# A change to a kernel

A Trainium2 kernel in raw Bass. Each change is traced through the code before it is run; then its result is given, and at the end why.

## The inputs

From the reference program:

~~~python
D_MODEL = 2048
BATCH = 1
SEQ = 256
DEPTH = 2
MEM_LEN = 256
HEAD_DIM = 128
N_MIX_HEADS = 12
N_MEM_HEADS = 4
MIX_WIDTH = N_MIX_HEADS * HEAD_DIM
MEM_WIDTH = N_MEM_HEADS * HEAD_DIM
CAT_WIDTH = MIX_WIDTH + MEM_WIDTH
Q_LORA = 512
KV_LORA = 512
QK_NOPE = 128
QK_ROPE = 64
V_HEAD = HEAD_DIM
ROPE_THETA = 10000.0
Q_BLOCK = 128
MLA_MIX_IN = Q_LORA + KV_LORA + QK_ROPE
MLA_IN = MLA_MIX_IN + MEM_WIDTH
CONV_WIDTH = 4
CHUNK = 64
GDN_MIX_IN = 4 * MIX_WIDTH + 2 * N_MIX_HEADS
GDN_IN = GDN_MIX_IN + MEM_WIDTH
D_FF = 4 * D_MODEL
ALPHA = (2 * DEPTH) ** 0.25
BETA_INIT = (8 * DEPTH) ** -0.25
N_MLA = (DEPTH + 1) // 2
N_GDN = DEPTH // 2
LN_EPS = 1e-5
RMS_EPS = 1e-6
kernel_name = "hybrid_mla_gdn_deepnorm_memory"
_drawn_inputs = setup_inputs
def setup_inputs(seed: int = 0) -> dict:
    key = jax.random.key(seed)
    ks = jax.random.split(key, 24)
    f32 = jnp.float32
    nrm = lambda k, shape, scale: jax.random.normal(k, shape, f32) * scale
    gain = lambda k, shape: 1.0 + 0.02 * jax.random.normal(k, shape, f32)
    offset = jax.random.randint(ks[2], (BATCH, 1), 0, 1024, dtype=jnp.int32)
    positions = (offset + jnp.arange(SEQ, dtype=jnp.int32)[None, :]).astype(jnp.int32)
    dt = jnp.exp(jax.random.uniform(ks[11], (N_GDN, N_MIX_HEADS), f32, np.log(1e-3), np.log(1e-1)))
    return {
        "x": jax.random.normal(ks[0], (BATCH, SEQ, D_MODEL), f32),
        "mem": jax.random.normal(ks[1], (BATCH, MEM_LEN, D_MODEL), f32),
        "positions": positions,
        "mla_w_in": nrm(ks[3], (N_MLA, D_MODEL, MLA_IN), D_MODEL ** -0.5),
        "mla_q_norm": gain(ks[4], (N_MLA, Q_LORA)),
        "mla_w_uq": nrm(ks[5], (N_MLA, Q_LORA, N_MIX_HEADS * (QK_NOPE + QK_ROPE)), Q_LORA ** -0.5),
        "mla_kv_norm": gain(ks[6], (N_MLA, KV_LORA)),
        "mla_w_ukv": nrm(ks[7], (N_MLA, KV_LORA, N_MIX_HEADS * (QK_NOPE + V_HEAD)), KV_LORA ** -0.5),
        "gdn_w_in": nrm(ks[8], (N_GDN, D_MODEL, GDN_IN), D_MODEL ** -0.5),
        "gdn_conv": nrm(ks[9], (N_GDN, CONV_WIDTH, 3 * MIX_WIDTH), CONV_WIDTH ** -0.5),
        "gdn_a_log": jnp.log(jax.random.uniform(ks[10], (N_GDN, N_MIX_HEADS), f32, 1.0, 16.0)),
        "gdn_dt_bias": dt + jnp.log(-jnp.expm1(-dt)),
        "gdn_o_norm": gain(ks[12], (N_GDN, HEAD_DIM)),
        "mem_w_kv": nrm(ks[13], (DEPTH, D_MODEL, 2 * MEM_WIDTH), D_MODEL ** -0.5),
        "w_out": nrm(ks[14], (DEPTH, CAT_WIDTH, D_MODEL), CAT_WIDTH ** -0.5 * BETA_INIT),
        "ln1_g": gain(ks[15], (DEPTH, D_MODEL)),
        "ln1_b": nrm(ks[16], (DEPTH, D_MODEL), 0.02),
        "mlp_w1": nrm(ks[17], (DEPTH, D_MODEL, D_FF), D_MODEL ** -0.5),
        "mlp_w2": nrm(ks[18], (DEPTH, D_FF, D_MODEL), D_FF ** -0.5 * BETA_INIT),
        "ln2_g": gain(ks[19], (DEPTH, D_MODEL)),
        "ln2_b": nrm(ks[20], (DEPTH, D_MODEL), 0.02),
    }
def setup_inputs(seed=0):
    import zlib
    import numpy as np
    out = dict(_drawn_inputs(seed))
    spreads = {}
    factors = {'mla_q_norm': 8.0,
     'mla_kv_norm': 8.0,
     'gdn_o_norm': 29.021,
     'mem': 3.629,
     'mem_w_kv': 3.543}
    for name, (base, spread) in spreads.items():
        noise = np.random.default_rng([zlib.crc32(name.encode()), seed]).standard_normal(out[name].shape)
        drawn = base * np.exp(spread * noise) if base else spread * noise
        out[name] = __import__('jax').numpy.asarray(drawn.astype(out[name].dtype))
    for name, factor in factors.items():
        out[name] = (out[name] * factor).astype(out[name].dtype)
    return out
~~~

## The kernel

This version passes the check below. Parts that the changes do not touch are left out, as marked.

~~~python
from contextlib import ExitStack
import numpy as np
import concourse.bass as bass
from concourse import mybir
F32 = mybir.dt.float32
F32R = mybir.dt.float32r
BF16 = mybir.dt.bfloat16
I32 = mybir.dt.int32
ACT = mybir.ActivationFunctionType
ALU = mybir.AluOpType
AX = mybir.AxisListType
P = 128
D = 2048
S = 256
TT = S // P
KT = D // P
NH = 12
NM = 4
MIXW = NH * P
LORA = 512
ROPE = 64
# ... lines 22 to 33 left out
CK = 2
CN = 512
PANEL = KT // CK
GROUPS = FF // D
UP = D // CN
GCH = 2 * UP * PANEL
# ... lines 40 to 42 left out
NC = S // CHUNK
# ... lines 44 to 49 left out
STAGES = [
    ("memk0", 1, PANEL), ("memv0", 1, PANEL), ("cq", 1, PANEL), ("ckv", 1, PANEL), ("kr", 1, 1),
    ("qm0", 1, PANEL), ("qrope", 2, 2), ("qnope", 3, 2), ("knope", 3, 2), ("v", 3, 2),
    ("out0", UP, PANEL), ("mlp0", 2 * UP * GROUPS, PANEL),
    ("memk1", 1, PANEL), ("memv1", 1, PANEL), ("ab", 1, 1),
    *[(f"{n}{g}", 1, PANEL) for g in range(HG) for n in "qkvz"],
    ("qm1", 1, PANEL), ("out1", UP, PANEL), ("mlp1", 2 * UP * GROUPS, PANEL),
# ... lines 57 to 60 left out
    at, n = {}, 0
    for name, k in stages:
        at[name] = n
        n += k
    return at, n
# ... lines 66 to 71 stand in the diff
    pass
def place(nc):
    b = Buffers()
    base = 16640
    end = 229344
    def at(name, shape, dt, offset):
        size = int(np.prod(shape[1:])) * (2 if dt == BF16 else 4)
        assert offset + size <= end, name
        buffer = nc.alloc_sbuf_tensor_at(name, shape, dt, offset=offset)
        return buffer, offset + (size + 31) // 32 * 32
    b.raw, o = at("raw", [P, NRAW, CK, CN], F32, base)
    b.whi, o = at("whi", [P, NSPLIT, CK, CN], F32R, o)
    b.wlo, o = at("wlo", [P, NSPLIT, CK, CN], F32R, o)
    x_region = o
    b.xh, o = at("xh", [P, KT, S], F32R, o)
    b.xl, o = at("xl", [P, KT, S], F32R, o)
    h_region = o
    b.hh, o = at("hh", [P, KT, S], F32R, o)
    b.hl, o = at("hl", [P, KT, S], F32R, o)
# ... lines 91 to 93 left out
    b.causal, o = at("causal", [P, TT, S], BF16, o)
# ... lines 95 to 104 left out
    b.xf, o = at("xf", [P, 2, 2 * S], F32, o)
    b.km, o = at("km", [P, NM, S], F32, o)
# ... lines 107 to 131 left out
    b.kb, o = at("kb", quad, F32, o)
# ... lines 133 to 143 left out
    b.orow = b.kb
    b.tg = b.nt
    b.aq = b.dt
    b.cv, r = at("cv", [P, GH, S], F32, h_region + 12 * S * 4)
    b.th, r = at("th", [P, GH, S], F32, h_region + KT * S * 4 + 12 * S * 4)
    b.ch, o = at("ch", [P, 8, S], F32R, stage)
# ... lines 150 to 156 stand in the diff
    b.ang, o = at("ang", [P, TT, HR], F32, o)
    b.turns, o = at("turns", [P, 2, TT, HR], F32, o)
    b.arg, o = at("arg", [P, 2, TT, HR], F32, o)
    b.trig, o = at("trig", [P, 2, TT, HR], F32, o)
# ... lines 161 to 165 left out
    b.krow, r = at("krow", [P, TT, ROPE], F32, r)
    b.krot, r = at("krot", [P, TT, 2, ROPE], F32, r)
    b.rtmp, r = at("rtmp", [P, 4, NH // 2 * HR * 2], F32, r)
    b.vrows, r = at("vrows", [P, TT, MIXW], F32, x_region)
    b.qrrow, r = at("qrrow", [P, TT, NH, ROPE], F32, r)
    b.qrt, r = at("qrt", [P, NH // 2, S], F32, r)
    b.prob, r = at("prob", [P, 2, TT, S], F32, r)
    b.probt, r = at("probt", [P, 2, 2 * S], F32, r)
    assert r <= h_region
    b.relu, o = at("relu", [P, 2, UP * S], F32, stage)
# ... lines 176 to 178 left out
class Semaphores:
    def __init__(self, signal):
# ... lines 181 to 186 left out
        self.chunk_used = signal("chunk_used")
# ... lines 188 to 203 left out
        self.z_ready = signal("z_ready")
# ... lines 205 to 217 left out
        self.c_rs = signal("c_rs")
        self.c_norm = signal("c_norm")
        self.kr_rows = signal("kr_rows")
        self.trig_set = signal("trig_set")
# ... lines 222 to 227 stand in the diff
        self.ab_rows = signal("ab_rows")
        self.g_raw = signal("g_raw")
        self.e_raw = signal("e_raw")
        self.l_raw = signal("l_raw")
# ... lines 232 to 296 left out
        self.o_lo = signal("o_lo")
        self.raw_ready = [self.raw_ready0, self.raw_ready1, self.raw_ready2, self.raw_ready3]
def build(nc, x, mem, positions_, mla_w_in, mla_q_norm, mla_w_uq, mla_kv_norm, mla_w_ukv, gdn_w_in, gdn_conv,
          gdn_a_log, gdn_dt_bias, gdn_o_norm, mem_w_kv, w_out, ln1_g, ln1_b, mlp_w1, mlp_w2, ln2_g, ln2_b, out):
    with ExitStack() as ctx:
        b = place(nc)
        sem = Semaphores(lambda name: ctx.enter_context(nc.semaphore(name)))
        panel_ps = [ctx.enter_context(nc.psum_tensor(f"panel{i}", [P, 2, 512], F32)) for i in range(2)]
        turn_ps = [ctx.enter_context(nc.psum_tensor(f"turn{i}", [P, 512], F32)) for i in range(2)]
        pt_ps = ctx.enter_context(nc.psum_tensor("pt", [P, 512], F32))
# ... lines 307 to 316 left out
        def _(sp):
            def load(c, src, off=0):
                slot = c % NRAW
                if c >= NRAW:
                    sp.wait_ge(sem.lo_ready, off + (c - NRAW + 1))
                inc = 32 // len(src)
                for dst, s in src:
                    sp.dma_start(dst(slot), s).then_inc(sem.raw_ready[slot], inc)
            def whole(w, kt, cols):
                return [(lambda slot: b.raw[:, slot],
                         w[kt * P:(kt + CK) * P, cols].rearrange("(t p) n -> p t n", p=P))]
            def panel(c0, w, n0, chunks=PANEL):
                for ci in range(chunks):
                    load(c0 + ci, whole(w, ci * CK, slice(n0, n0 + CN)))
            def heads_of(w, kt, width, h0, nh, lo, hi):
                out_ = []
                for k in range(CK):
                    src = w[(kt + k) * P:(kt + k + 1) * P, :].rearrange("p (h c) -> p h c", c=width)[:, h0:h0 + nh, lo:hi]
                    n = nh * (hi - lo)
                    out_.append((lambda slot, k=k, n=n, c=hi - lo:
# ... lines 337 to 341 left out
            def mlp(l, name):
                c0 = CHUNK_AT[name]
                with sp.Fori(0, GROUPS) as g:
                    for u in range(UP):
                        for ci in range(PANEL):
                            load(c0 + u * PANEL + ci,
                                 [(lambda slot: b.raw[:, slot],
                                   mlp_w1[l, ci * CK * P:(ci + 1) * CK * P, bass.ds(g * D + u * CN, CN)]
                                   .rearrange("(t p) n -> p t n", p=P))], g * GCH)
                    for u in range(UP):
                        for ci in range(PANEL):
                            load(c0 + (UP + u) * PANEL + ci,
                                 [(lambda slot: b.raw[:, slot],
                                   mlp_w2[l, bass.ds(g * D + ci * CK * P, CK * P), u * CN:(u + 1) * CN]
                                   .rearrange("(t p) n -> p t n", p=P))], g * GCH)
            panel(CHUNK_AT["memk0"], mem_w_kv[0], 0)
            panel(CHUNK_AT["memv0"], mem_w_kv[0], CN)
            panel(CHUNK_AT["cq"], mla_w_in[0], 0)
            panel(CHUNK_AT["ckv"], mla_w_in[0], LORA)
            load(CHUNK_AT["kr"], [(lambda slot: b.raw[:, slot].rearrange("p t (k c) -> p (t k) c", c=ROPE),
                                   mla_w_in[0, :, 2 * LORA:2 * LORA + ROPE].rearrange("(t p) n -> p t n", p=P))])
            panel(CHUNK_AT["qm0"], mla_w_in[0], 2 * LORA + ROPE)
            for name, w, width, nh, lo, hi in (("qrope", mla_w_uq, QKD, 6, P, QKD), ("qnope", mla_w_uq, QKD, 4, 0, P),
                                               ("knope", mla_w_ukv, 2 * P, 4, 0, P), ("v", mla_w_ukv, 2 * P, 4, P, 2 * P)):
# ... lines 366 to 377 stand in the diff
            panel(CHUNK_AT["memk1"], mem_w_kv[1], 0)
            panel(CHUNK_AT["memv1"], mem_w_kv[1], CN)
            load(CHUNK_AT["ab"], [(lambda slot: b.raw[:, slot].rearrange("p t (k c) -> p (t k) c", c=ROPE),
                                   gdn_w_in[0, :, GDN_AB:GDN_AB + ROPE].rearrange("(t p) n -> p t n", p=P))])
            for g in range(HG):
                for i, n in enumerate("qkvz"):
                    panel(CHUNK_AT[f"{n}{g}"], gdn_w_in[0], i * MIXW + g * CN)
            panel(CHUNK_AT["qm1"], gdn_w_in[0], GDN_QM)
            for u in range(UP):
                if u == 2:
                    sp.wait_ge(sem.o_lo, NH + 2 * NM)
                    gain_rows(ln1_g[1:2, :], ln1_b[1:2, :])
                panel(CHUNK_AT["out1"] + u * PANEL, w_out[1], u * CN)
            mlp(1, "mlp1")
            sp.wait_ge(sem.z_ready, 4)
            gain_rows(ln2_g[1:2, :], ln2_b[1:2, :])
            for j in range(4):
                for t in range(TT):
                    sp.wait_ge(sem.fin, 2 * j + t + 1)
                    c = slice(j * CN, (j + 1) * CN)
# ... lines 398 to 400 left out
        def _(pe):
            def panel_t(p, c0, chunks, ah, al, ready, off=0, poff=0, part=None):
                ps = panel_ps[p % 2]
                first, after = part or (0, chunks)
                if p >= 2 and first == 0:
                    pe.wait_ge(sem.panel_free, poff + (p - 1))
                for ci in range(first, after):
                    c = c0 + ci
                    slot = c % NSPLIT
                    pe.wait_ge(sem.lo_ready, off + (c + 1))
                    ready(ci)
                    for j in range(4):
                        o = ps[:, j // 2, (j % 2) * S:(j % 2 + 1) * S]
                        cols = slice(j * P, (j + 1) * P)
                        for k in range(CK):
                            kt = ci * CK + k
                            start = ci == 0 and k == 0 and j % 2 == 0
                            stop = ci == chunks - 1 and k == CK - 1
                            nc.tensor.matmul(o, b.whi[:, slot, k, cols], ah[:, kt, :], start=start, stop=False,
                                             skip_group_check=True)
                            nc.tensor.matmul(o, b.whi[:, slot, k, cols], al[:, kt, :], start=False, stop=False,
                                             skip_group_check=True)
# ... lines 423 to 435 stand in the diff
                    hi = b.whi[:, slot].rearrange("p t (k c) -> p (t k) c", c=CN * CK // ck)
                    lo = b.wlo[:, slot].rearrange("p t (k c) -> p (t k) c", c=CN * CK // ck)
                    for t in range(TT):
                        for k in range(ck):
                            kt = ci * ck + k
                            toks = slice(t * P, (t + 1) * P)
                            start = ci == 0 and k == 0
                            stop = ci == chunks - 1 and k == ck - 1
                            nc.tensor.matmul(ps[:, t, 0:n], ah[:, kt, toks], hi[:, k, 0:n], start=start, stop=False)
                            nc.tensor.matmul(ps[:, t, 0:n], ah[:, kt, toks], lo[:, k, 0:n], start=False, stop=False)
                            last = nc.tensor.matmul(ps[:, t, 0:n], al[:, kt, toks], hi[:, k, 0:n], start=False,
                                                    stop=stop)
                    last.then_inc(sem.chunk_used, 1)
# ... lines 449 to 457 left out
            def after_turn(name, per=CK):
                return lambda ci: pe.wait_ge(sem.turn_lo, TURN_AT[name] + (ci + 1) * per // 2)
# ... lines 460 to 466 left out
            for k in range(PANEL):
                panel_t(PANEL_AT["memk0"], CHUNK_AT["memk0"], PANEL, b.hh, b.hl, after_turn("mem0"), part=(k, k + 1))
# ... lines 469 to 486 left out
            for t in range(TT):
                last = nc.tensor.transpose(pt_ps[:, t * P:(t + 1) * P],
                                           b.krot[:, t].rearrange("p a c -> p (a c)"), b.ident[:, :])
            last.then_inc(sem.rot_t, 1)
            for i in range(2):
                panel_r(PANEL_AT["qrope"] + i, CHUNK_AT["qrope"] + 2 * i, 2, b.ch, b.cl, after_turn("cq"), n=6 * ROPE)
            for i in range(3):
                panel_t(PANEL_AT["qnope"] + i, CHUNK_AT["qnope"] + 2 * i, 2, b.ch, b.cl, after_turn("cq"))
            for i in range(3):
                panel_t(PANEL_AT["knope"] + i, CHUNK_AT["knope"] + 2 * i, 2, b.ch[:, 4:8, :], b.cl[:, 4:8, :],
                        after_turn("ckv"))
            for i in range(3):
                panel_r(PANEL_AT["v"] + i, CHUNK_AT["v"] + 2 * i, 2, b.ch[:, 4:8, :], b.cl[:, 4:8, :],
                        after_turn("ckv"))
            pe.wait_ge(sem.rot_done, 3)
            for g in range(3):
                pe.wait_ge(sem.rot_out, g + 1)
                for i in range(2):
                    for t in range(TT):
                        pair = 2 * g + i
                        last = nc.tensor.transpose(
                            pt_ps[:, (i * TT + t) * P:(i * TT + t + 1) * P],
                            b.qrrow[:, t, 2 * pair:2 * pair + 2, :].rearrange("p a c -> p (a c)"), b.ident[:, :])
                last.then_inc(sem.rot_t, 1)
            def scores(n, causal, q, k, rope):
                ps = turn_ps[n % 2]
                if n >= 2:
                    pe.wait_ge(sem.exp_done, n - 1)
                if causal:
                    nc.tensor.matmul(ps[:, :], b.identb[:, :], b.causal[:, :, :].rearrange("p t s -> p (t s)"),
                                     start=True, stop=False, skip_group_check=True)
                for t in range(TT):
                    toks = slice(t * P, (t + 1) * P)
                    nk = P * (t + 1) if causal else S
# ... lines 521 to 530 stand in the diff
            def turn_probs(n):
                pe.wait_ge(sem.norm_done, n + 1)
                if n >= 1:
                    pe.wait_ge(sem.pt_out, n)
                for i, (kb, t) in enumerate(key_blocks(n)):
                    last = nc.tensor.transpose(pt_ps[:, i * P:(i + 1) * P],
                                               b.prob[:, n % 2, t, kb * P:(kb + 1) * P], b.ident[:, :])
                last.then_inc(sem.pt_done, 1)
            def values(n, v):
                pe.wait_ge(sem.pt_out, n + 1)
                if n >= 1:
                    pe.wait_ge(sem.o_lo, n)
                blocks = key_blocks(n)
                for kb in range(TT):
                    tiles = [t for k, t in blocks if k == kb]
                    i = blocks.index((kb, tiles[0])) * P
# ... lines 547 to 557 stand in the diff
                        values(n0 + i - 3, heads[i - 3]["v"])
# ... lines 559 to 571 stand in the diff
                    turn(TURN_AT[name] + k, b.z, 2 * k)
            def mlp(l, name, turned, k0):
                p0, c0 = PANEL_AT[name], CHUNK_AT[name]
                for k in range(PANEL // 2):
                    norm_turns(turned, k0, 2 * k, 2 * k + 2)
                    panel_t(p0, c0, PANEL, b.xh, b.xl, after_turn(turned), part=(k, k + 1))
# ... lines 578 to 580 left out
            def mlp_group(l, name, turned, g, done=0):
                p0, c0 = PANEL_AT[name], CHUNK_AT[name]
                off, poff = g * GCH, g * 2 * UP
                for u in range(UP):
                    panel_t(p0 + u, c0 + u * PANEL, PANEL, b.xh, b.xl, after_turn(turned), off, poff,
                            part=(done if u == 0 else 0, PANEL))
                for u in range(UP):
                    panel_r(p0 + UP + u, c0 + (UP + u) * PANEL, PANEL, b.hh, b.hl,
                            lambda ci: pe.wait_ge(sem.hid_lo, g * UP + (GROUPS * UP * l + ci * CK // UP + 1)),
                            off=off, poff=poff)
            mlp(0, "mlp0", "ln1_0", 0)
            pe.wait_ge(sem.mem_in, 32)
            for k in range(PANEL // 2):
                for i in (2 * k, 2 * k + 1):
                    turn(TURN_AT["mem1"] + i, b.mrow, 2 * i)
                panel_t(PANEL_AT["memk1"], CHUNK_AT["memk1"], PANEL, b.hh, b.hl, after_turn("mem1"), part=(k, k + 1))
            panel_t(PANEL_AT["memk1"], CHUNK_AT["memk1"], PANEL, b.hh, b.hl, after_turn("mem1"), part=(PANEL // 2, PANEL))
            for k in range(PANEL // 2):
                panel_r(PANEL_AT["memv1"], CHUNK_AT["memv1"], PANEL, b.hh, b.hl, after_turn("mem1"), part=(k, k + 1))
                norm_turns("ln2_0", 8, 2 * k, 2 * k + 2)
            panel_r(PANEL_AT["memv1"], CHUNK_AT["memv1"], PANEL, b.hh, b.hl, after_turn("mem1"), part=(PANEL // 2, PANEL))
            panel_r(PANEL_AT["ab"], CHUNK_AT["ab"], 1, b.xh, b.xl, after_turn("ln2_0", KT), n=ROPE, ck=KT)
            side_ps = [pt_ps, o_ps]
            def conv_turns(g, i):
                p = PANEL_AT[f"q{g}"] + i
# ... lines 606 to 617 left out
            def beside(g, i0, n=1):
                for i in range(i0, i0 + n):
                    if i < PANEL:
                        panel_r(PANEL_AT[f"z{g}"], CHUNK_AT[f"z{g}"], PANEL, b.xh, b.xl, after_turn("ln2_0"),
                                part=(i, i + 1))
# ... lines 623 to 625 left out
            def gdn(g):
# ... lines 627 to 637 left out
                for t in tiles:
# ... lines 639 to 641 left out
                    each(lambda h, o, s_: nc.tensor.transpose(o, b.kb[:, t, h, :], b.ident[:, :]), side_ps[t], sem.p_kbt)
# ... lines 643 to 659 left out
                for t in tiles:
                    pe.wait_ge(sem.d_diff, n0 + t + 1)
                    each(lambda h, o, s_: nc.tensor.matmul(o, b.kt[:, t, h, :], b.kbt[:, t, h, :], start=s_, stop=True,
                                                           skip_group_check=True), side_ps[t], sem.p_l)
                for t in tiles:
                    pe.wait_ge(sem.a_qdt, n0 + t + 1)
                    each(lambda h, o, s_: nc.tensor.matmul(o, b.kt[:, t, h, :], b.qt[:, t, h, :], start=s_, stop=True,
                                                           skip_group_check=True), turn_ps[t], sem.p_aq)
# ... lines 668 to 694 left out
                for t in tiles:
                    pe.wait_ge(sem.d_xt, (g + 1) * LEVELS * TT - TT + t + 1)
                    pe.wait_ge(sem.kd_set, g + 1)
                    each(lambda h, o, s_: nc.tensor.matmul(o, b.kb[:, t, h, :], b.xt[:, t, h, :], start=s_, stop=True,
                                                           skip_group_check=True), turn_ps[t], sem.p_w)
                    each(lambda h, o, s_: nc.tensor.matmul(o, b.xt[:, t, h, :], b.vr[:, t, h, :], start=s_, stop=True,
                                                           skip_group_check=True), side_ps[t], sem.p_u)
# ... lines 702 to 704 left out
                for j in range(NC):
# ... lines 706 to 709 left out
                    if j:
                        pe.wait_ge(sem.d_s, g * (NC - 1) + j)
                        each(lambda h, o, s_: nc.tensor.matmul(o[r, :], b.wt[:, t, h, r], state[:, h, :], start=s_,
                                                               stop=True, skip_group_check=True), turn_ps[0], sem.p_vn)
# ... lines 714 to 718 left out
                    if j < NC - 1:
                        each(lambda h, o, s_: nc.tensor.matmul(o, b.kr[r, t, h, :], b.vn[r, 0, h, :], start=s_, stop=True,
                                                               skip_group_check=True), turn_ps[1], sem.p_ds)
                    each(lambda h, o, s_: nc.tensor.matmul(o[r, :], b.aq[r, t, h, r], b.vn[r, 0, h, :],
                                                           start=j == 0 and s_, stop=True, skip_group_check=True),
# ... lines 724 to 736 left out
            nc.tensor.matmul(turn_ps[0][:, 32:32 + TT * NH], b.blk[:, :], glog, start=False, stop=True,
                             skip_group_check=True)
            for j in range(NC):
                c = CHUNK * (j % 2)
                last = nc.tensor.matmul(turn_ps[1][:, j * NH:(j + 1) * NH], b.blk[:, c:c + 1].to_broadcast((P, P)),
                                        b.glog[:, j // 2, :], start=j == 0, stop=True, skip_group_check=True)
            last.then_inc(sem.p_gc, 1)
            turned_panel("q0", 2, PANEL)
            for g in range(HG):
# ... lines 746 to 748 left out
                    turned_panel(name, 3 if g and i == 1 else 0, place)
                    conv_turns(g, i - 1)
                    turned_panel(name, place, PANEL)
# ... lines 752 to 760 stand in the diff
        def _(act):
            def split(c, off=0):
                slot = c % NRAW
                uses = chunk_uses(slot, c)
                act.wait_ge(sem.raw_ready[slot], off * (32 // NRAW) + 32 * uses)
                if c >= NSPLIT:
                    act.wait_ge(sem.chunk_used, off + (c - NSPLIT + 1))
                nc.scalar.activation(b.whi[:, c % NSPLIT], b.raw[:, slot], ACT.Copy).then_inc(sem.hi_ready, 1)
            fed = [0]
            def feed(k):
                for _ in range(k):
                    if fed[0] < CHUNKS:
                        split(fed[0])
                        fed[0] += 1
            def panel_end(name, i=0, off=0):
                chunks = {n: c for n, _, c in STAGES}[name]
                c = CHUNK_AT[name] + (i + 1) * chunks
                act.wait_ge(sem.chunk_used, off + c)
            def banks(name, i=0):
                return panel_ps[(PANEL_AT[name] + i) % 2]
            def split_turn(g, dst, kt):
                act.wait_ge(sem.turn_f, g + 1)
                nc.scalar.activation(dst[:, kt:kt + 2, :].rearrange("p k s -> p (k s)"), b.xf[:, g % 2, :],
                                     ACT.Copy).then_inc(sem.turn_hi, 1)
            def take_t(name, i, dst, h0, scale):
                panel_end(name, i)
                for j in range(2):
                    last = nc.scalar.activation(dst[:, h0 + 2 * j:h0 + 2 * j + 2, :].rearrange("p k s -> p (k s)"),
                                                banks(name, i)[:, j, :], ACT.Copy, scale=scale)
# ... lines 790 to 806 left out
            for k in range(8):
                if k % 2 == 0:
                    feed(1)
                split_turn(TURN_AT["mem0"] + k, b.hh, 2 * k)
# ... lines 811 to 819 left out
            for t in range(TT):
                last = nc.scalar.activation(b.vm[:, t, :], banks("memv0")[:, t, :], ACT.Copy)
            last.then_inc(sem.panel_free, 1)
            for name, dst in (("cq", b.cqrow), ("ckv", b.ckvrow)):
                feed(PANEL)
                panel_end(name)
                for t in range(TT):
                    last = nc.scalar.activation(dst[:, t, :], banks(name)[:, t, :], ACT.Copy)
# ... lines 828 to 832 left out
            for t in range(TT):
                last = nc.scalar.activation(b.krow[:, t, :], banks("kr")[:, t, 0:ROPE], ACT.Copy)
            last.then_inc(sem.panel_free, 1)
            feed(PANEL)
            take_t("qm0", 0, b.qm, 0, scale_mem)
# ... lines 838 to 844 stand in the diff
                for t in range(TT):
                    last = nc.scalar.activation(b.qrrow[:, t, 6 * i:6 * i + 6, :].rearrange("p h c -> p (h c)"),
                                                banks("qrope", i)[:, t, 0:6 * ROPE], ACT.Copy, scale=scale_mla)
                last.then_inc(sem.panel_free, 1)
            for i in range(3):
                feed(2)
                take_t("qnope", i, b.qn, 4 * i, scale_mla)
            for i in range(3):
                feed(2)
                take_t("knope", i, b.kn, 4 * i, 1.0)
            for i in range(3):
                feed(2)
                panel_end("v", i)
                for t in range(TT):
                    last = nc.scalar.activation(b.vrows[:, t, i * CN:(i + 1) * CN], banks("v", i)[:, t, :], ACT.Copy)
                last.then_inc(sem.panel_free, 1)
            for g in range(3):
                act.wait_ge(sem.rot_t, g + 2)
                nc.scalar.activation(b.qrt[:, 2 * g:2 * g + 2, :].rearrange("p k s -> p (k s)"), pt_ps[:, :],
                                     ACT.Copy).then_inc(sem.rot_out, 1)
            def exps(n):
# ... lines 866 to 868 left out
                for t in range(TT):
                    last = nc.scalar.activation(b.prob[:, n % 2, t, :], turn_ps[n % 2][:, t * S:(t + 1) * S], ACT.Exp,
                                                bias=b.mx[:, n % 2, t:t + 1], accum_out=b.sums[:, n % 2, t:t + 1])
                last.then_inc(sem.exp_done, 1)
            def probs_out(n):
                act.wait_ge(sem.pt_done, n + 1)
                if n >= 2:
                    act.wait_ge(sem.o_done, n - 1)
                width = 2 * S if n >= NH else 2 * S - P
                nc.scalar.activation(b.probt[:, n % 2, 0:width], pt_ps[:, 0:width], ACT.Copy).then_inc(sem.pt_out, 1)
# ... lines 879 to 885 stand in the diff
                    if i < n0 + n:
# ... lines 887 to 894 stand in the diff
                    c = slice(j * CN, (j + 1) * CN)
                    nc.scalar.activation(b.z[:, t, c], b.z[:, t, c], ACT.Identity, bias=b.nmr[:, t:t + 1],
                                         scale=b.rs[:, t:t + 1]).then_inc(sem.ln_n, 1)
# ... lines 898 to 905 left out
            def mlp_group(l, name, g, last_group=False):
                c0, off = CHUNK_AT[name], g * GCH
                for u in range(2 * UP):
                    splits = PANEL - NSPLIT if last_group and u == 2 * UP - 1 else PANEL
                    for j in range(splits if u >= UP else PANEL - 1):
                        split(c0 + NSPLIT + u * PANEL + j, off)
                    if u >= UP:
                        continue
                    panel_end(name, u, off)
# ... lines 915 to 917 left out
                    for j in range(2):
                        last = nc.scalar.activation(b.relu[:, u % 2, j * CN:(j + 1) * CN], banks(name, u)[:, j, :],
                                                    ACT.Relu)
                    last.then_inc(sem.panel_free, 1)
                    split(c0 + NSPLIT + u * PANEL + PANEL - 1, off)
                    act.wait_ge(sem.sq_done, g * UP + (m + 1))
                    nc.scalar.activation(b.hh[:, 4 * u:4 * u + 4, :].rearrange("p k s -> p (k s)"),
                                         b.relu[:, u % 2, :], ACT.Copy).then_inc(sem.hid_hi, 1)
# ... lines 926 to 933 left out
            act.wait_ge(sem.chunk_used, CHUNK_AT["memk1"])
# ... lines 935 to 989 left out
            def z_rows(g):
# ... lines 991 to 996 left out
                act.wait_ge(sem.panel_free, PANEL_AT[f"z{g}"] + 1)
# ... lines 998 to 1003 left out
            def gdn(g):
# ... lines 1005 to 1036 left out
                for j in range(NC):
                    if j:
                        feed(1)
                    r = slice(CHUNK * (j % 2), CHUNK * (j % 2 + 1))
                    act.wait_ge(sem.p_o, g * NC + j + 1)
                    nc.scalar.activation(b.orow[r, j // 2].rearrange("p h c -> p (h c)"), side_ps[j // 2][r, :],
                                         ACT.Copy).then_inc(sem.a_o, 1)
                feed(1)
                for k in range(2):
                    split_turn(TURN_AT[f"gdn{g}"] + k, b.hh, g * GH + 2 * k)
            feed(PANEL)
            act.wait_ge(sem.z_ready, 3)
            for g in range(HG):
# ... lines 1050 to 1055 left out
                conv(g, 1)
                feed(PANEL // 2 + 1)
                rows_out(g, 1)
                feed(PANEL // 2 - 1)
# ... lines 1060 to 1067 stand in the diff
                norm_block(3, j)
        @block.vector
        def _(dve):
# ... lines 1071 to 1075 left out
            def split(c, off=0):
                dve.wait_ge(sem.hi_ready, off + (c + 1))
# ... lines 1078 to 1080 left out
            def feed(k):
                for _ in range(k):
                    if fed[0] < CHUNKS:
                        split(fed[0])
                        fed[0] += 1
            def turn_out(g, kt, gain=None, bias=None):
# ... lines 1087 to 1092 left out
                for i in range(2):
                    c = slice(i * S, (i + 1) * S)
# ... lines 1095 to 1142 left out
            def row_norm(i, name, row):
                dve.wait_ge(sem.panel_free, PANEL_AT[name] + 1)
# ... lines 1145 to 1172 left out
                                                   b.rinv[:, n % 2, t:t + 1], None, ALU.mult)
                last.then_inc(sem.norm_done, 1)
            def head_lo(n):
                dve.wait_ge(sem.o_hi, n + 1)
# ... lines 1177 to 1183 stand in the diff
                    if n0 <= i - 1 < n0 + n:
# ... lines 1185 to 1193 stand in the diff
                                                   ALU.add)
                last.then_inc(sem.panel_free, 1)
                dve.wait_ge(sem.panel_free, g * 2 * UP + (PANEL_AT[name] + u + 1))
                for t in range(TT):
                    nc.vector.bn_stats(b.stats[:, t, u % UP, :], b.z[:, t, c]).then_inc(sem.stats_in, 1)
            def stage_sums(panels):
                dve.wait_ge(sem.stats_in, TT * panels)
# ... lines 1201 to 1210 stand in the diff
                feed(1)
            def norm_out(name, l, which, splits=False):
                for i in range(8):
                    if splits and i % 2 == 0:
                        feed(1)
                    turn_out(TURN_AT[name] + i, 2 * i, gain=lambda kt: vcol(0, norm_cols("g" + which, l) + kt),
                             bias=lambda kt: vcol(0, norm_cols("b" + which, l) + kt))
            def mlp_group(l, name, g, last_group=False):
                c0, off = CHUNK_AT[name], g * GCH
                for u in range(2 * UP):
                    splits = PANEL - NSPLIT if last_group and u == 2 * UP - 1 else PANEL
                    for j in range(min(splits, PANEL - 1)):
                        split(c0 + NSPLIT + u * PANEL + j, off)
                    m = UP * GROUPS * l + u
                    if u < UP:
                        dve.wait_ge(sem.panel_free, g * 2 * UP + (PANEL_AT[name] + u + 1))
                        nc.vector.tensor_tensor(b.relu[:, u % 2, :], b.relu[:, u % 2, :], b.relu[:, u % 2, :],
                                                ALU.mult).then_inc(sem.sq_done, 1)
                    else:
                        if u == UP:
                            dve.wait_ge(sem.z_ready, 2 * l + 2)
                        add_rows(name, u, g)
                    if splits == PANEL:
                        split(c0 + NSPLIT + u * PANEL + PANEL - 1, off)
# ... lines 1235 to 1252 left out
            dve.wait_ge(sem.panel_free, PANEL_AT["ab"] + 1)
# ... lines 1254 to 1274 left out
            def conv(g, i):
# ... lines 1276 to 1278 left out
                for j in range(TAPS - 1):
                    shift = TAPS - 1 - j
                    for h in range(GH):
                        blk = i * NH + g * GH + h
                        ps = panel_ps[p % 2][:, h // 2, h % 2 * S:(h % 2 + 1) * S]
# ... lines 1284 to 1296 left out
            def heads(x_):
# ... lines 1298 to 1305 left out
            def row_sums(g, i):
                dve.wait_ge(sem.panel_free, PANEL_AT["qk"[i] + str(g)] + 1)
# ... lines 1308 to 1317 left out
            def gdn(g):
                n0 = g * TT
                times(b.kb[:, :, :, :], b.kr[:, :, :, :], per_head(b.beta, g)).then_inc(sem.kb_set, 1)
                feed(4)
                dve.wait_ge(sem.panel_free, PANEL_AT[f"v{g}"] + 1)
# ... lines 1323 to 1399 left out
                nc.vector.tensor_reduce(b.ss[:, 2, :], heads(b.nt), AX.X, ALU.add).then_inc(sem.o_ss, 1)
# ... lines 1401 to 1407 left out
            dve.wait_ge(sem.z_ready, 3)
            dve.wait_ge(sem.eg_set, 1)
            for g in range(HG):
# ... lines 1411 to 1416 left out
                row_sums(g, 0)
                feed(2)
                unit_rows(g)
# ... lines 1420 to 1428 stand in the diff
                feed(1)
            norm_out("ln1_1", 1, "1")
            mlp(1, "mlp1", True)
            stage_sums(2 * (UP + UP * GROUPS))
            def finish(k):
                dve.wait_ge(sem.gb_in, 32 * k)
                for j in range(4):
                    for t in range(TT):
                        c = slice(j * CN, (j + 1) * CN)
# ... lines 1438 to 1442 left out
        def _(pool):
# ... lines 1444 to 1454 left out
            link(nc.gpsimd.memset(b.causal[:, :, :], 0.0))
            link(nc.gpsimd.affine_select(out=b.causal[:, :, :], in_=b.causal[:, :, :], compare_op=ALU.is_ge, fill=NEG,
                                         base=0, pattern=[[P, TT], [-1, S]], channel_multiplier=1))
            freq = 1.0 / (np.float32(ROPE_THETA) ** (np.arange(0, ROPE, 2, dtype=np.float32) / np.float32(ROPE)))
# ... lines 1459 to 1461 left out
            def turn_lo(g, hi, lo, kt):
# ... lines 1463 to 1469 left out
            for k in range(8):
                turn_lo(TURN_AT["mem0"] + k, b.hh, b.hl, 2 * k)
# ... lines 1472 to 1491 left out
            nc.gpsimd.tensor_scalar(b.z[:, :, :].rearrange("p t n -> p (t n)"), b.z[:, :, :].rearrange("p t n -> p (t n)"),
                                    ALPHA, None, ALU.mult).then_inc(sem.z_ready, 1)
# ... lines 1494 to 1496 left out
            def rotate(x1, x2, t, n, o1, o2):
                sin, cos = (b.trig[:, i, t, :].unsqueeze(1).to_broadcast((P, n, HR)) for i in range(2))
                tmp = [b.rtmp[:, i, 0:n * HR].rearrange("p (n c) -> p n c", c=HR) for i in range(4)]
                nc.gpsimd.tensor_tensor(tmp[0], x1, cos, ALU.mult)
                nc.gpsimd.tensor_tensor(tmp[1], x2, sin, ALU.mult)
                nc.gpsimd.tensor_tensor(tmp[2], x2, cos, ALU.mult)
# ... lines 1503 to 1508 stand in the diff
            row_rs(1)
            pool.wait_ge(sem.trig_out, 1)
            pool.wait_ge(sem.panel_free, PANEL_AT["kr"] + 1)
            for t in range(TT):
                link(rotate(b.krow[:, t, 0:HR].unsqueeze(1), b.krow[:, t, HR:ROPE].unsqueeze(1), t, 1,
                            b.krot[:, t, 0:1, 0:HR], b.krot[:, t, 0:1, HR:ROPE]))
# ... lines 1515 to 1517 left out
            pool.wait_ge(sem.panel_free, PANEL_AT["qnope"])
            for t in range(TT):
                ins = rotate(b.qrrow[:, t, :, 0:HR], b.qrrow[:, t, :, HR:ROPE], t, NH, b.qrrow[:, t, :, 0:HR],
                             b.qrrow[:, t, :, HR:ROPE])
# ... lines 1522 to 1528 left out
            def norm(k, name):
# ... lines 1530 to 1537 left out
                last.then_inc(sem.z_ready, 1)
            def mlp(l):
                with pool.Fori(0, GROUPS) as g:
                    for u in range(UP):
                        pool.wait_ge(sem.hid_hi, g * UP + (UP * GROUPS * l + u + 1))
                        nc.gpsimd.tensor_tensor(b.hl[:, 4 * u:4 * u + 4, :].rearrange("p k s -> p (k s)"),
# ... lines 1544 to 1613 left out
~~~

## The check

Each version is built for the chip and then run in the instruction-level simulator with its race detector on. The run must end, and the outputs must be finite and agree with the reference within bounds. A version can fail by a data race, a semaphore race, a deadlock, NaN or inf, wrong values, a read of memory that it has not written, or a refusal by the build. The simulator fills memory that was never written with NaN and refuses most reads of bytes that still belong to an earlier tile.

## Change 1, to the kernel above

~~~diff
--- before.py
+++ after.py
@@ -66,6 +66,10 @@
 PANEL_AT, PANELS = positions([(n, p) for n, p, _ in STAGES])
 CHUNK_AT, CHUNKS = positions([(n, p * c) for n, p, c in STAGES])
 TURN_AT, NTURNS = positions(TURNS)
+def out_chunk(name, u, ci):
+    if u < 2:
+        return CHUNK_AT[name] + 2 * ci + u
+    return CHUNK_AT[name] + u * PANEL + ci
 def chunk_uses(slot, c):
     return (c - slot) // NRAW + 1
 class Buffers:
@@ -150,7 +154,7 @@
     b.cl, o = at("cl", [P, 8, S], F32R, o)
     b.qn, o = at("qn", [P, NH, S], F32, o)
     b.kn, o = at("kn", [P, NH, S], F32, o)
-    b.krt, o = at("krt", [P, S], F32, o)
+    b.krt, o = at("krt", [P, 2, S], F32, o)
     b.invf, o = at("invf", [P, HR], F32, o)
     b.pos, o = at("pos", [P, TT], I32, o)
     b.posf, o = at("posf", [P, TT], F32, o)
@@ -222,6 +226,7 @@
         self.rot_done = signal("rot_done")
         self.rot_t = signal("rot_t")
         self.rot_out = signal("rot_out")
+        self.krt_zero = signal("krt_zero")
         self.q_rows = signal("q_rows")
         self.masks_set = signal("masks_set")
         self.gate_in = signal("gate_in")
@@ -366,12 +371,15 @@
                 for i in range(NH // nh):
                     for ci in range(2):
                         load(CHUNK_AT[name] + 2 * i + ci, heads_of(w[0], ci * CK, width, i * nh, nh, lo, hi))
-            for u in range(UP):
-                if u == 2:
+            for ci in range(PANEL):
+                for u in range(2):
+                    load(out_chunk("out0", u, ci), whole(w_out[0], ci * CK, slice(u * CN, (u + 1) * CN)))
+            for u in range(2, UP):
+                if u == 3:
                     sp.wait_ge(sem.o_lo, NH + NM)
                     gain_rows(ln1_g[0:1, :], ln1_b[0:1, :])
                     sp.dma_start(b.mrow[:, :, :], mem[0].rearrange("(t p) n -> p t n", p=P)).then_inc(sem.mem_in, 16)
-                panel(CHUNK_AT["out0"] + u * PANEL, w_out[0], u * CN)
+                panel(out_chunk("out0", u, 0), w_out[0], u * CN)
             mlp(0, "mlp0")
             sp.wait_ge(sem.z_ready, 2)
             gain_rows(ln2_g[0:1, :], ln2_b[0:1, :])
@@ -423,13 +431,13 @@
                             last = nc.tensor.matmul(o, b.wlo[:, slot, k, cols], ah[:, kt, :], start=False,
                                                     stop=stop, skip_group_check=True)
                     last.then_inc(sem.chunk_used, 1)
-            def panel_r(p, c0, chunks, ah, al, ready, n=CN, ck=CK, off=0, poff=0, part=None):
+            def panel_r(p, c0, chunks, ah, al, ready, n=CN, ck=CK, off=0, poff=0, part=None, at=None):
                 ps = panel_ps[p % 2]
                 first, after = part or (0, chunks)
                 if p >= 2 and first == 0:
                     pe.wait_ge(sem.panel_free, poff + (p - 1))
                 for ci in range(first, after):
-                    c = c0 + ci
+                    c = at(ci) if at else c0 + ci
                     slot = c % NSPLIT
                     pe.wait_ge(sem.lo_ready, off + (c + 1))
                     ready(ci)
@@ -521,10 +529,9 @@
                     last = nc.tensor.matmul(ps[:, t * S:t * S + nk], q[:, toks], k[:, 0:nk], start=not causal and t == 0,
                                             stop=not rope, skip_group_check=True)
                     if rope:
-                        lo, pair = rope
-                        last = nc.tensor.matmul(ps[:, t * S:t * S + nk], b.qrt[lo:lo + ROPE, pair, toks],
-                                                b.krt[lo:lo + ROPE, 0:nk], start=False, stop=True,
-                                                skip_group_check=True)
+                        half, pair = rope
+                        last = nc.tensor.matmul(ps[:, t * S:t * S + nk], b.qrt[:, pair, toks], b.krt[:, half, 0:nk],
+                                                start=False, stop=True, skip_group_check=True)
                 last.then_inc(sem.scored, 1)
             def key_blocks(n):
                 return [(kb, t) for kb in range(TT) for t in range(TT) if n >= NH or t >= kb]
@@ -547,11 +554,12 @@
                     last = nc.tensor.matmul(o_ps[:, tiles[0] * P:S], v(kb), b.probt[:, n % 2, i:i + len(tiles) * P],
                                             start=kb == 0, stop=kb == TT - 1, skip_group_check=True)
                 last.then_inc(sem.o_done, 1)
-            def attention(n0, heads):
+            def attention(n0, heads, between):
                 n = len(heads)
                 for i in range(n + 3):
                     if i < n:
                         scores(n0 + i, heads[i]["causal"], heads[i]["q"], heads[i]["k"], heads[i]["rope"])
+                    between(i)
                     if 2 <= i < n + 2:
                         turn_probs(n0 + i - 2)
                     if i >= 3:
@@ -559,13 +567,22 @@
             pe.wait_ge(sem.rot_out, 4)
             pe.wait_ge(sem.const_set, 2)
             pe.wait_ge(sem.panel_free, PANEL_AT["out0"])
+            def out0_chunk(j):
+                u, ci = j % 2, j // 2
+                panel_r(PANEL_AT["out0"] + u, None, PANEL, b.hh, b.hl, lambda ci: pe.wait_ge(sem.o_lo, 2 * ci + 2),
+                        part=(ci, ci + 1), at=lambda ci: out_chunk("out0", u, ci))
+            def out1_chunk(ci):
+                panel_r(PANEL_AT["out1"], CHUNK_AT["out1"], PANEL, b.hh, b.hl,
+                        lambda ci: pe.wait_ge(sem.o_lo, NH + NM + max(0, 2 * ci + 2 - NH)), part=(ci, ci + 1))
             mem_heads = [dict(causal=False, q=b.qm[:, h, :], k=b.km[:, h, :], rope=None,
                               v=lambda kb, h=h: b.vm[:, kb, h * P:(h + 1) * P]) for h in range(NM)]
-            attention(0, [dict(causal=True, q=b.qn[:, h, :], k=b.kn[:, h, :], rope=(ROPE * (h % 2), h // 2),
-                               v=lambda kb, h=h: b.vrows[:, kb, h * P:(h + 1) * P]) for h in range(NH)] + mem_heads)
-            pe.wait_ge(sem.o_lo, NH + NM)
-            for u in range(UP):
-                panel_r(PANEL_AT["out0"] + u, CHUNK_AT["out0"] + u * PANEL, PANEL, b.hh, b.hl, lambda ci: None)
+            attention(0, [dict(causal=True, q=b.qn[:, h, :], k=b.kn[:, h, :], rope=(h % 2, h // 2),
+                               v=lambda kb, h=h: b.vrows[:, kb, h * P:(h + 1) * P]) for h in range(NH)] + mem_heads,
+                      lambda i: out0_chunk(i - 5) if i >= 5 else None)
+            for j in range(NH + NM - 2, 2 * PANEL):
+                out0_chunk(j)
+            for u in range(2, UP):
+                panel_r(PANEL_AT["out0"] + u, out_chunk("out0", u, 0), PANEL, b.hh, b.hl, lambda ci: None)
             def norm_turns(name, k0, first, after):
                 for k in range(first, after):
                     pe.wait_ge(sem.ln_n, k0 + 2 * (k // 2) + 2)
@@ -752,9 +769,10 @@
                 gdn(g)
             pe.wait_ge(sem.turn_lo, TURN_AT["ln1_1"])
             pe.wait_ge(sem.panel_free, PANEL_AT["out1"])
-            attention(NH + NM, mem_heads)
-            pe.wait_ge(sem.o_lo, NH + 2 * NM)
-            for u in range(UP):
+            attention(NH + NM, mem_heads, lambda i: out1_chunk(i) if i < NH // CK else None)
+            for ci in range(NH // CK, PANEL):
+                out1_chunk(ci)
+            for u in range(1, UP):
                 panel_r(PANEL_AT["out1"] + u, CHUNK_AT["out1"] + u * PANEL, PANEL, b.hh, b.hl, lambda ci: None)
             mlp(1, "mlp1", "ln1_1", 16)
         @block.scalar
@@ -838,7 +856,11 @@
             for k in range(2):
                 split_turn(TURN_AT["ckv"] + k, b.ch, 4 + 2 * k)
             act.wait_ge(sem.rot_t, 1)
-            nc.scalar.activation(b.krt[:, :], pt_ps[:, 0:S], ACT.Copy).then_inc(sem.rot_out, 1)
+            act.wait_ge(sem.krt_zero, 1)
+            for i in range(2):
+                r = slice(i * ROPE, (i + 1) * ROPE)
+                last = nc.scalar.activation(b.krt[r, i, :], pt_ps[r, 0:S], ACT.Copy)
+            last.then_inc(sem.rot_out, 1)
             for i in range(2):
                 feed(2)
                 panel_end("qrope", i)
@@ -879,7 +901,7 @@
             def head_hi(n):
                 act.wait_ge(sem.o_done, n + 1)
                 nc.scalar.activation(b.hh[:, n if n < KT else n - NM, :], o_ps[:, 0:S], ACT.Copy).then_inc(sem.o_hi, 1)
-            def attention(n0, n):
+            def attention(n0, n, fed_from, fed_steps):
                 for i in range(n0, n0 + n + 3):
                     if n0 <= i - 2 < n0 + n:
                         probs_out(i - 2)
@@ -887,8 +909,10 @@
                         exps(i)
                     if i - 3 >= n0:
                         head_hi(i - 3)
-            attention(0, NH + NM)
-            feed(UP * PANEL)
+                    if fed_from <= i - n0 < fed_from + fed_steps:
+                        feed(1)
+            attention(0, NH + NM, 5, NH + NM - 2)
+            feed(UP * PANEL - (NH + NM - 2))
             def norm_block(k, j):
                 act.wait_ge(sem.ln_rs, k + 1)
                 for t in range(TT):
@@ -1060,8 +1084,8 @@
                 conv(g, 2)
                 gdn(g)
             take_t("qm1", 0, b.qm, 0, scale_mem)
-            attention(NH + NM, NM)
-            feed(UP * PANEL)
+            attention(NH + NM, NM, 0, NH // CK)
+            feed(UP * PANEL - NH // CK)
             norm(2, "ln1_1")
             mlp(1, "mlp1", True)
             for j in range(4):
@@ -1177,7 +1201,7 @@
                 kt = n if n < KT else n - NM
                 nc.vector.tensor_tensor(b.hl[:, kt, :], o_ps[:, 0:S], b.hh[:, kt, :].bitcast(F32),
                                         ALU.subtract).then_inc(sem.o_lo, 1)
-            def attention(n0, n):
+            def attention(n0, n, fed_from, fed_steps):
                 for i in range(n0, n0 + n + 3):
                     if i < n0 + n:
                         maxima(i)
@@ -1185,9 +1209,14 @@
                         divide(i - 1)
                     if i - 3 >= n0:
                         head_lo(i - 3)
+                    if fed_from <= i - n0 < fed_from + fed_steps:
+                        feed(1)
             def add_rows(name, u, g=0):
                 chunks = {n: c for n, _, c in STAGES}[name]
-                dve.wait_ge(sem.chunk_used, g * GCH + (CHUNK_AT[name] + (u + 1) * chunks))
+                if name == "out0":
+                    dve.wait_ge(sem.chunk_used, out_chunk(name, u, PANEL - 1) + 1)
+                else:
+                    dve.wait_ge(sem.chunk_used, g * GCH + (CHUNK_AT[name] + (u + 1) * chunks))
                 c = slice(u % UP * CN, (u % UP + 1) * CN)
                 for t in range(TT):
                     last = nc.vector.tensor_tensor(b.z[:, t, c], panel_ps[(PANEL_AT[name] + u) % 2][:, t, :], b.z[:, t, c],
@@ -1201,10 +1230,10 @@
                 for t in range(TT):
                     last = nc.vector.bn_aggr(b.mv[:, t, :], b.stats[:, t, :, :].rearrange("p a c -> p (a c)"))
                 last.then_inc(sem.ln_mv, 1)
-            attention(0, NH + NM)
+            attention(0, NH + NM, 5, NH + NM - 2)
             dve.wait_ge(sem.z_ready, 1)
             for u in range(UP):
-                feed(PANEL - 1)
+                feed(1 if u == 0 else 0 if u == 1 else PANEL - 1)
                 add_rows("out0", u)
                 if u == UP - 1:
                     stage_sums(UP)
@@ -1420,9 +1449,9 @@
                 feed(2)
                 conv(g, 2)
                 gdn(g)
-            attention(NH + NM, NM)
+            attention(NH + NM, NM, 0, NH // CK)
             for u in range(UP):
-                feed(PANEL - 1)
+                feed(PANEL - 1 - (NH // CK if u == 0 else 0))
                 add_rows("out1", u)
                 if u == UP - 1:
                     stage_sums(2 * UP + UP * GROUPS)
@@ -1503,6 +1532,8 @@
                 link(nc.gpsimd.tensor_tensor(tmp[3], x1, sin, ALU.mult))
                 nc.gpsimd.tensor_tensor(o1, tmp[0], tmp[1], ALU.subtract)
                 return nc.gpsimd.tensor_tensor(o2, tmp[2], tmp[3], ALU.add)
+            pool.wait_ge(sem.z_ready, 1)
+            nc.gpsimd.memset(b.krt[:, :, :], 0.0).then_inc(sem.krt_zero, 1)
             row_rs(0)
             for k in range(2):
                 turn_lo(TURN_AT["cq"] + k, b.ch, b.cl, 2 * k)
~~~

### Trace

1. Hunks in order.
- `out_chunk`: numbers `out0` chunks `2*ci+u` for u<2, else `u*PANEL+ci`.
- `krt` goes from [P,S] to [P,2,S] F32, 1024 more bytes per partition. New semaphore `krt_zero`.
- SP: loads the first two `out0` panels interleaved; `gain_rows` and the `mrow` load move from u==2 to u==3.
- `panel_r`: gains `at`.
- `scores`: rope matmul contracts 128 rows of `qrt` against `krt[:, half]`.
- PE attention: takes `between`. `out0` chunks 0..13 run inside attention at steps 5..18, chunks 14 and 15 after it; six `out1` chunks run inside the second attention.
- ACT: writes two halves of `krt` after `krt_zero`; feeds 14 or 6 chunks inside attention, the rest after.
- DVE: the same feeds inside attention; `add_rows` wait changed for `out0`; feed counts changed in both panel loops.
- Pool: memset of `krt` after `z_ready` 1.

2. Chunk numbering. With PANEL=8, u=0 gives 0,2,..,14 and u=1 gives 1,3,..,15; u=2 starts at 16 and u=3 at 24. SP issues ci outer, u inner, so loads go 0,1,2,..,15, then 16.., in rising order. PE's `out0_chunk(j)` uses u=j%2, ci=j//2, hence chunk j. Slots agree, and this closes.

3. `krt`. Who fills the zero halves? Pool's memset fills both, ACT waits `krt_zero` 1, then writes rows 0:64 of half 0 and rows 64:128 of half 1 from the same rows of `pt_ps`. `last.then_inc(sem.rot_out, 1)` comes from the second copy; ACT is strict FIFO by the Trainium skill's PSUM page. PE waits `rot_out` 4 before scoring. For head h, half h%2 zeroes the other head's rows of `qrt[:, pair]`, whose values are finite, so the sum is the old 64-row product. The transposed `krot` has two 64-row copies (a, c), as the old slice at lo=64 needed. The offset growth is 1 KiB; the total cannot be formed because placement lines are left out. What the new bytes overlap earlier is likewise not shown.

4. Does PE read `hh`/`hl` too early? At step i, `values(i-3)` runs. Chunk k runs at step 5+k and waits `o_lo >= 2*(k//2)+2`. k=0: o_lo 2, from head 1, whose values ran at step 4. k=7 (step 12): needs 8; head 7 ran at step 10. k=13 (step 18): needs 14; head 13 ran at step 16. Chunks 14 and 15 need 16, from head 15 at step 18. `head_lo` increments after `hl` is written and itself waits `o_hi`. Closed.

5. PSUM. Panels 0 and 1 of `out0` are both open, in different `panel_ps` entries, since `p % 2` differs. Each [P,2,512] F32 entry is two banks, one per t. `start` occurs only at ci==0,k==0, so no group clears another's bits. Panel u=0 waits `panel_free >= out0-1`, u=1 waits `>= out0`; PE already waited `PANEL_AT["out0"]`. Panels 2 and 3 wait for the `add_rows` of 0 and 1. Closed.

6. Can feeds inside attention block? Take L as the lead of splits over use. ACT's feed at step 5+k, for a lead of NSPLIT, waits `chunk_used >= out0+k+1`, which is PE's chunk k at step 5+k. Before it PE needs `scores(5+k)`, which needs `exp_done` 4+k, from ACT step 3+k. ACT's own step does `probs_out(3+k)`, for which PE's `turn_probs(3+k)` follows `out0_chunk(k)`; that chunk needs neither this feed nor this step's copy. At k=0 it needs `o_lo` 2, from DVE step 4. No cycle.

7. `out1`. Chunks 0..5 read kt 0..11, written by GDN turns and covered by the wait on `turn_lo` at `TURN_AT["ln1_1"]`. Chunk 6 waits 16+2=18, chunk 7 waits 20: heads 16..19 write kt 12..15. Closed.

8. Total feeds over `out1`. ACT: 6 + (32-6) = 32. DVE: 6 in attention, then u=0: `feed(PANEL - 1 - 6)` = 1, plus the `feed(1)` that ends each trip; then 8, 8, 8. Sum 6+2+24 = 32. These agree.

9. Total feeds over `out0`. ACT: 14 + `feed(UP * PANEL - (NH + NM - 2))` = 14+18 = 32. DVE: 14, then `feed(1 if u == 0 else 0 if u == 1 else PANEL - 1)`. The context line `feed(1)` after `stage_sums(UP)` is indented to the loop body, so it runs for every u. In the passing code this makes 4*(7+1)=32. Now: u=0: 1+1, u=1: 0+1, u=2: 7+1, u=3: 7+1. Sum 14+2+1+8+8 = 33.

10. Is the thirty-third a real split? `fed[0] < CHUNKS` does not stop it, since the later stages hold many chunks. The MLP code starts with explicit `split(c0 + NSPLIT + u * PANEL + j, off)` on both engines, so the passing counts leave all chunks below `mlp0+NSPLIT` split on both. The extra DVE split is therefore of chunk `mlp0+NSPLIT`, if no feeds sit in the norm between. It waits `hi_ready >= mlp0+NSPLIT+1`.

11. Who can raise that? Only ACT's split of that chunk, which waits `chunk_used >= c - NSPLIT + 1 = mlp0+1`. That is PE's first `mlp0` chunk, which waits `after_turn("ln1_0")`, hence `turn_lo`. `turn_lo` follows ACT's `split_turn`, which waits `turn_f`, produced by DVE's `turn_out` in `norm_out`. `norm_out` for ln1_0 is behind the blocked `feed(1)` on the same DVE queue. The cycle is DVE feed, ACT split, PE chunk, turned x, DVE `turn_out`.

12. Could left-out lines of the norm change this? If the ln1_0 norm fed chunks on both engines (`splits=True`), DVE would be one ahead. Its first norm feed at i=0 would need ACT's second norm feed, placed behind `split_turn` 0, which needs DVE's `turn_out` 0. If instead ACT supplied one more than DVE, the passing version would not meet at `c0+NSPLIT`. Even a version that slid through would repeat one chunk in the MLP and leave `lo_ready` one high, so the count would still be wrong.

13. Remaining places. DVE's `add_rows("out0", 0)` waits `out0+15` and u=1 waits `out0+16`. DVE's splits 15 and 16 need used 15 and 16, supplied by PE chunks 14 and 15. The u=1 trailing feed needs used 17, the first chunk of panel 2, free after `add_rows` 0. So the stream runs on until the end of u=3. SP's `gain_rows` at u==3 waits `o_lo` 16, reached by then.

14. Weighing. The interleaving, PSUM and rope changes close as far as printed. The DVE feed total of 33 against ACT's 32 is certain on every schedule and is met at the end of the `out0` loop, before any output. The forecast is a hang, with DVE waiting on `hi_ready`. The remaining doubt lies in unseen feeds around the norm and in the unseen `krt` neighbours.

Verdict before the run: it deadlocks (chance of passing: 5 in 100).

### Result

The version deadlocked.

~~~text
DeadlockException: Deadlock detected!
simulate(): machine quiescent with 65 timeline(s) still parked — deadlock:
  core 0 I-14540: parked on SemWait { wait: SyncWait { sync_type: semaphore, id: 120, ant_name: Some("turn_f"), wait_mode: sem_ge_imm, wait_value: Some(21), wait_reg: None }, receive_overhead_ns: 8 }
  core 0 I-16982: parked on SemWait { wait: SyncWait { sync_type: semaphore, id: 104, ant_name: Some("hi_ready"), wait_mode: sem_ge_imm, wait_value: Some(100), wait_reg: None }, receive_overhead_ns: 7 }
  core 0 I-19078: parked on SemWait { wait: SyncWait { sync_type: semaphore, id: 121, ant_name: Some("turn_hi"), wait_mode: sem_ge_imm, wait_value: Some(21), wait_reg: None }, receive_overhead_ns: 35 }
[cut]
~~~

## Trying a fix

Steps 9 to 11 found this. DVE's thirty-third `out0` feed is chunk 99, hence `hi_ready` 100; ACT's `turn_f` 21 and the `turn_hi` 21 wait are likely the first `ln1_0` turn. The message is cut. DVE must feed 32.

~~~diff
--- before.py
+++ after.py
@@ -1234,5 +1234,5 @@
             dve.wait_ge(sem.z_ready, 1)
             for u in range(UP):
-                feed(1 if u == 0 else 0 if u == 1 else PANEL - 1)
+                feed(0 if u < 2 else PANEL - 1)
                 add_rows("out0", u)
                 if u == UP - 1:
~~~

DVE now feeds 14, then 1, 1, 8 and 8, which is ACT's 32. With the likely lead of four, attention splits through `out0` chunk 17, so both early `add_rows` calls have their chunks, and the old pattern resumes at u=2. The `out1` counts already agree. The remaining risk is a fault hidden behind the hang, in the second attention or in `krt` placement; the run already got past the first attention. Chance of passing: 88 in 100.

The patched version passed the check.

The patched version passed, so the hang is gone and no second fault stood behind it in this check; it was not run on a chip. The patch cures the fault by evening the counts and adds no wait. It gives up one DVE split ahead of `add_rows("out0", 0)`; that split now follows it. The interleaved `out0` loads, the feeds in attention and the `krt` change stay, and `out1` needs no mending.

## Why change 1 failed

The deciding rule is in the code: before a norm, the DVE must not feed a chunk that ACT splits only after that norm's turns. Before the change the `out0` loop kept to it, because 4 × (7 + 1) = 32 matched ACT's `feed(UP * PANEL)`. ACT and DVE queues are strict FIFO by the Trainium skill's PSUM page, so a chip would hang too (not run).

The trace in hindsight. The forecast was right. Step 9 decided it, and steps 10 and 11 closed the cycle through `turn_out`. Step 12 reasoned about left-out norm lines, and its remark on a version that "slid through" was a guess; the message settles that the DVE stops before the MLP. Steps 10 and 11 took the meeting point `mlp0+NSPLIT` from the MLP code, and chunk 99 fits it if NSPLIT is 4, whose line is not printed. The doubt over the neighbours of `krt` is settled for the simulator by the patched version, which keeps that buffer.

To carry over. When prefetch feeds are moved into an earlier loop, total the feeds on each engine over the whole stage, including an unchanged trailing `feed(1)`, and compare the totals before the next phase where one engine waits on the other.
